# A change to a kernel

A Trainium2 kernel in Tile. Each change is traced through the code before it is run; then its result is given, and at the end why.

## The inputs

From the reference program:

~~~python
D_MODEL = 1024
BATCH = 1
SEQ = 1024
DEPTH = 2
N_EVEN = (DEPTH + 1) // 2
N_ODD = DEPTH // 2
CONV_WIDTH = D_MODEL // 2
CONV_KERNEL = 31
SSM_WIDTH = D_MODEL // 2
SSM_GROUP = 16
SSM_GROUPS = SSM_WIDTH // SSM_GROUP
SSM_STATE = 64
EVEN_IN = 3 * CONV_WIDTH + 2 * SSM_WIDTH
EVEN_MIX = CONV_WIDTH + SSM_WIDTH
ATTN_HEAD_DIM = 128
ATTN_PATTERNS = ((128, 1), (512, 4), (2048, 16))
N_PATTERNS = len(ATTN_PATTERNS)
HEADS_PER_PATTERN = D_MODEL // ATTN_HEAD_DIM
ATTN_QKV = N_PATTERNS * HEADS_PER_PATTERN * ATTN_HEAD_DIM
ATTN_WIDTH = HEADS_PER_PATTERN * ATTN_HEAD_DIM
ODD_IN = 3 * ATTN_QKV + ATTN_WIDTH
ATTN_SCALE = ATTN_HEAD_DIM ** -0.5
ROPE_THETA = 10000.0
EPS = 1e-6
NEG_INF = -1e30
kernel_name = "hybrid_conv_s5_dilated_attn_trunk"
~~~

The reference program's inputs, by name, type and shape:

~~~text
x: float32 [1, 1024, 1024]
c: float32 [1, 1024]
positions: int32 [1, 1024]
mod_w: float32 [2, 1024, 3072]
mod_b: float32 [2, 3072]
norm_w: float32 [2, 1024]
even_w_in: float32 [1, 1024, 2560]
conv_dw_w: float32 [1, 31, 512]
conv_dw_b: float32 [1, 512]
conv_ln_w: float32 [1, 512]
conv_ln_b: float32 [1, 512]
ssm_lam_re: float32 [1, 32, 64]
ssm_lam_im: float32 [1, 32, 64]
ssm_log_dt: float32 [1, 32]
ssm_b_re: float32 [1, 32, 64, 16]
ssm_b_im: float32 [1, 32, 64, 16]
ssm_c_re: float32 [1, 32, 16, 64]
ssm_c_im: float32 [1, 32, 16, 64]
ssm_d: float32 [1, 512]
ssm_glu_w: float32 [1, 512, 512]
ssm_glu_b: float32 [1, 512]
even_w_out: float32 [1, 1024, 1024]
attn_w_in: float32 [1, 1024, 10240]
attn_q_norm_w: float32 [1, 128]
attn_k_norm_w: float32 [1, 128]
attn_w_out: float32 [1, 1024, 1024]
~~~

## The kernel

This version passes the check below. Parts that the changes do not touch are left out, as marked.

~~~python
import math
from contextlib import ExitStack, contextmanager
import numpy as np
import concourse.bass as bass
import concourse.tile as tile
from concourse import mybir
F32 = mybir.dt.float32
F32R = mybir.dt.float32r
I32 = mybir.dt.int32
AF = mybir.ActivationFunctionType
ALU = mybir.AluOpType
AX = mybir.AxisListType
PSUM = bass.MemoryType.PSUM
DRAM = bass.MemoryType.DRAM
EPS = 1e-6
MAGIC = 12582912.0
NEG = -1e30
TURN = 6.2831845
_COLS = {}
def _cols():
    if not _COLS:
        o = 0
        for name, n in (("norm_w", 16), ("mod_b", 48), ("conv_b", 4), ("ln_w", 4),
                        ("ln_b", 4), ("glu_b", 4), ("d_skip", 4), ("lam_re", 16), ("lam_im", 16),
                        ("log_dt", 16), ("c_re", 256), ("c_im", 256),
                        ("hsel", 16), ("csel", 8), ("chunk", 128)):
            _COLS[name] = (o, n)
            o += n
        _COLS["_"] = (o, 0)
    return _COLS
_COLS1 = {}
# ... lines 32 to 38 stand in the diff
    return _COLS1
def split_parts(v, bits, n):
    out = []
    for i in range(n - 1):
        e = math.floor(math.log2(abs(v)))
        q = 2.0 ** (e - bits + 1)
        p = round(v / q) * q
        out.append(p)
        v -= p
    out.append(float(np.float32(v)))
    return out
MODS = ((0, 16), (0, 20), (1, 8), (1, 12), (1, 0), (1, 4), (1, 16), (1, 20))
class Trunk:
    def __init__(self, ctx, tc, I, out, stop0=False):
        self.ctx, self.tc, self.nc, self.I, self.out = ctx, tc, tc.nc, I, out
        self.stop0 = stop0
        self.seq = {}
        nc = self.nc
        self.consts = ctx.enter_context(tc.tile_pool(name="consts", bufs=1))
        self.up = ctx.enter_context(tc.tile_pool(name="up", bufs=1))
        self.dram = ctx.enter_context(tc.tile_pool(name="dram", bufs=1, space=DRAM))
    def u(self, name, dt=F32, shape=None, tag="u"):
        t = self.up.tile([128, 1024], dt, tag=tag, name=name, bufs={"u": 20, "cv": 5, "mw": 1}[tag])
        shape = shape or [128, 1024]
        n = math.prod(shape[1:])
        t = t[:, 0:n]
        if len(shape) == 2:
            return t
        d = {f"a{i}": v for i, v in enumerate(shape[1:])}
# ... lines 68 to 77 left out
    def prep(self):
# ... lines 79 to 82 left out
        self.c0 = self.cx0.enter_context(self.tc.tile_pool(name="c0", bufs=1))
# ... lines 84 to 90 left out
        self.P = {k: self.pk[:, o:o + m] for k, (o, m) in cols.items() if k != "_"}
# ... lines 92 to 114 left out
        self.sd = self.dram.tile([8, 32, 128], F32, name="sd")
# ... lines 116 to 119 left out
    def exp_acc(self, pool, y, shape, nm):
        nc = self.nc
        v = nc.vector
        t = lambda s, dt=F32: pool.tile(shape, dt, tag="ex" + s, name=nm + s, bufs=2 if s == "r" else 1)
# ... lines 124 to 137 left out
        for i, m in enumerate((n1, n)):
# ... lines 139 to 157 left out
    def rsqrt_parts(self, pool, ps, w, nm, out, scale=1.0, tag="e"):
# ... lines 159 to 161 left out
        nc.scalar.activation(out, ps, AF.Abs_reciprocal_sqrt, scale=scale, bias=self.eps)
        nc.vector.tensor_scalar(v, ps, scale, EPS, ALU.mult, ALU.add)
# ... lines 164 to 172 left out
    def split(self, hi, lo, src, heng="scalar", leng="vector"):
        nc = self.nc
        if heng == "scalar":
            nc.scalar.activation(hi, src, AF.Copy)
        else:
            getattr(nc, heng).tensor_copy(hi, src)
        getattr(nc, leng).tensor_tensor(lo, src, hi.bitcast(F32), op=ALU.subtract)
    def affine(self, hi, lo, x, g, rs, sh, eng="vector"):
        nc = self.nc
        nc.vector.scalar_tensor_tensor(x, x, g, rs, ALU.mult, ALU.mult)
        nc.scalar.activation(hi, x, AF.Identity, bias=sh)
        self.rest(lo, x, sh, hi, eng)
    def rest(self, lo, x, sh, hi, eng):
        nc = self.nc
        if eng == "vector":
            nc.vector.scalar_tensor_tensor(lo, x, sh, hi.bitcast(F32), ALU.add, ALU.subtract)
        else:
            nc.gpsimd.tensor_scalar(x, x, sh, None, ALU.add)
            nc.gpsimd.tensor_tensor(lo, x, hi.bitcast(F32), op=ALU.subtract)
    def mm3(self, ps, lh, ll, rh, rl, first, last):
        mm = self.nc.tensor.matmul
        mm(ps, lhsT=lh, rhs=rh, start=first, stop=False)
        mm(ps, lhsT=lh, rhs=rl, start=False, stop=False)
        mm(ps, lhsT=ll, rhs=rh, start=False, stop=last)
    def dot_c(self, out, w, c):
        self.nc.vector.tensor_tensor_reduce(out=w, in0=w, in1=self.cb[:, c], scale=1.0, scalar=0.0, op0=ALU.mult,
# ... lines 199 to 207 left out
    def mod_dots(self):
# ... lines 209 to 211 left out
        halves = [(layer, m, i) for layer, m0 in MODS for m in range(m0, m0 + 4) for i in range(2)]
# ... lines 213 to 218 left out
        for n, (layer, m, i) in enumerate(halves):
# ... lines 220 to 222 left out
            self.dot_c(h[:, n % 8 // 2, i:i + 1], w[n % 3], slice(512 * i, 512 * i + 512))
# ... lines 224 to 234 left out
    def layer0(self):
        nc, tc, I = self.nc, self.tc, self.I
        with self.cx0 as cx:
# ... lines 238 to 241 left out
            S = self.S = self.u
            def ps(name, shape=None, tag="ps"):
                return pp.tile(shape or [128, 512], F32, tag=tag, name=name, bufs=3)
            def pm(name, shape=None):
                return ps(name, shape, "pm")
            def pc(name):
                return pp.tile([128, 2, 512], F32, tag="pc", name=name, bufs=1)
            def E(name):
# ... lines 250 to 257 left out
            def fetch_w(j, src, kt):
                raws[j] = wp.tile([128, kt, 128], F32, tag="raw", name=f"wr{j}", bufs=3)
                nc.sync.dma_start(raws[j].rearrange("p k n -> p (k n)"), src)
            def split_w(j):
                raw = raws.pop(j)
                hi = wp.tile(list(raw.shape), F32R, tag="wh", name=f"wh{j}")
                lo = wp.tile(list(raw.shape), F32R, tag="wl", name=f"wl{j}")
# ... lines 265 to 275 left out
            with tc.tile_pool(name="start", bufs=8) as sp, order:
                mw, xk, wu, sq = {}, [], [], {}
                hh, hl = [], []
                st = [pm("st0"), pm("st1")]
                H = lambda h: slice(h * 512, h * 512 + 512)
                with self.prio(-500000):
                    for k in range(8):
                        xk.append(S(f"x{k}", tag="u" if k < 3 else "cv"))
                        nc.sync.dma_start(xk[k], I["x"][:, k])
                def squares(k, base=None):
                    for h in range(2):
                        q = E(f"sq{k}_{h}") if base is None else sp.tile([128, 512], F32, tag="sq", name=f"sq{k}_{h}",
# ... lines 288 to 290 left out
                def add(k):
                    for h in range(2):
                        nc.vector.tensor_tensor(sq[k, h], sq[k, h], sq[k + 1, h], op=ALU.add)
                        nc.tensor.matmul(st[h], lhsT=self.ones, rhs=sq[k, h], start=(k == 0), stop=False)
# ... lines 295 to 300 left out
                def split_u(k):
# ... lines 302 to 306 left out
                    raw = raws.pop(("u", k))
                    wu.extend((hi[:, i], lo[:, i]) for i in range(2))
                    if k:
                        nc.scalar.activation(hi, raw, AF.Copy)
# ... lines 311 to 316 left out
                def mods(m):
                    c = self.mod[0][m]
                    self.dot_c(c, mw[m], slice(0, 1024))
                    nc.vector.tensor_tensor(c, c, self.mod_bias(0, m), op=ALU.add)
                    self.mod_scale(m)
                def shift(m):
                    w = mw[m].rearrange("p (k n) -> p k n", k=8)
                    for k in range(8):
                        nc.tensor.matmul(sh[:, m % 2, m:m + 1], lhsT=w[:, k], rhs=self.ccol[:, k:k + 1],
                                         start=(k == 0), stop=(k == 7))
                def shift_add(m):
                    nc.vector.tensor_tensor(self.mod[0][m], sh[:, m % 2, m:m + 1], self.mod_bias(0, m), op=ALU.add)
# ... lines 329 to 352 left out
                for h in range(2):
                    nc.scalar.activation(self.cb[:, H(h)], cp[:, h], AF.Copy, scale=1024.0)
# ... lines 355 to 359 left out
                for h in range(2):
                    for k in (6, 7):
                        nc.tensor.matmul(st[h], lhsT=self.ones, rhs=sq[k, h], start=False, stop=(k == 7))
                rsb = sp.tile([128, 1024], F32, name="rsb", bufs=1)
                self.csel = self.c0.tile([128, 8], F32, name="csel")
                sh = pc("sh")
                pu, place = self.ssm_u_psum(ps, pm)
                for k in range(8):
                    hh.append(self.u(f"h0h{k}", F32R))
                    hl.append(self.u(f"h0l{k}", F32R))
                    if k == 0:
                        parts = [self.rsqrt_parts(ep, st[h], 512, f"rs{h}", rsb[:, H(h)]) for h in range(2)]
# ... lines 372 to 402 left out
                nc.vector.tensor_copy(self.csel, self.P["csel"])
# ... lines 404 to 442 left out
            def at(t, fn, *a):
                side.setdefault(t, []).append(lambda: fn(*a))
# ... lines 445 to 468 left out
            for j, t in enumerate((21, 22, 23, 24)):
# ... lines 470 to 478 left out
            def ln_center(b, i):
                mu = ln[b]["mu"]
                q = []
                for j in (2 * i, 2 * i + 1):
                    x = cutb(acc[j], b)
                    nc.vector.scalar_tensor_tensor(x, short(mu), -2.0, x, ALU.mult, ALU.add)
                    q.append(E(f"lq{b}{j}"))
# ... lines 486 to 492 left out
            def ln_rsqrt(b):
                ln[b]["y"] = self.rsqrt(ep, ln[b]["va"], 512, f"lr{b}", E(f"lr{b}"), 2.0)
            def ln_norm(b, js):
                for j in js:
                    x = cutb(acc[j], b)
                    nc.vector.tensor_tensor(x, x, short(ln[b]["y"]), op=ALU.mult)
                    nc.scalar.activation(x, x, AF.Silu, scale=self.P["ln_w"][:, j:j + 1],
                                         bias=self.P["ln_b"][:, j:j + 1])
# ... lines 501 to 519 left out
            def out_s(j, b):
                yc[4 + j][b] = (gb, ga)[b].tile([128, 2, 512], F32R, tag="g", name=f"yc{4 + j}_{b}")
                y = cutb(ysg[j], b)
                nc.vector.tensor_tensor(y, y, short(zs.pop((j, b))), op=ALU.mult)
# ... lines 524 to 534 left out
            def evac(key, h, p):
# ... lines 536 to 539 left out
                elif key in (4, 5, 6, 7):
                    sg[h] = E(f"sg{h}")
                    nc.scalar.activation(short(sg[h]), late(p), AF.Sigmoid)
                elif key in (0, 1, 2, 3):
                    if h == 0:
                        at_[key] = S(f"at{key}", tag="cv")
# ... lines 546 to 549 left out
                elif key in (16, 17, 18, 19):
                    t = E("z")
# ... lines 552 to 558 left out
                else:
                    m, s = int(key[1]), slice(h * 512, (h + 1) * 512)
                    t = E(f"gs{m}_{h}")
                    nc.scalar.activation(t, p, AF.Sigmoid, bias=self.P["glu_b"][:, m:m + 1])
                    nc.vector.tensor_tensor(ysg[m][:, s], ysg[m][:, s], t, op=ALU.mult)
            done = None
            for t in range(42):
# ... lines 566 to 571 left out
                for fn in side.pop(t, ()):
                    fn()
                p = ps(f"p{key}_{h}")
                hi, lo = wt[key]
                s = slice(h * 512, (h + 1) * 512)
# ... lines 577 to 588 left out
            def fetch_x(m, b):
                with self.prio(-100000):
                    xr[m, b] = self.u(f"xr{m}_{b}", shape=[128, 512], tag="cv")
                    nc.sync.dma_start(xr[m, b], I["xp"][m][:, b * 512:b * 512 + 512])
            def residual(p, m, b):
                x = self.x1
                if m % 2 == 0:
                    x[m // 2] = S(f"x1_{m}_{b}", shape=[128, 2, 512])
                x = x[m // 2][:, m % 2]
                nc.vector.scalar_tensor_tensor(x, p, self.mod[0][16 + m], xr.pop((m, b)), ALU.mult, ALU.add)
                if m == 0:
                    self.q1 = self.u(f"xq{b}", shape=[128, 512], tag="cv")
                    nc.scalar.activation(self.q1, x, AF.Square)
                else:
                    q = E(f"xq{m}{b}")
# ... lines 604 to 606 left out
            st = {}
            x0 = []
            def stat():
# ... lines 610 to 612 left out
                st["r"] = self.u("rs10", shape=[128, 512], tag="cv")
                self.rsqrt(ep, p, 512, "rs10", st["r"])
            def hidden(k):
                h = self.h1[k][0] = self.u(f"h1_{k}_0", F32R, [128, 2, 512])
                self.affine(h[:, 0], h[:, 1], x0[k // 2][:, k % 2], self.g[1][k], st["r"], self.mod[1][k],
# ... lines 618 to 625 left out
            for i in range(21, len(seq)):
# ... lines 627 to 632 left out
                for fn in side.pop(t, ()):
                    fn()
                whole = len(key) == 2
                if whole or key[2] == "b":
                    po[m] = (ps if (m % 2 if whole else m < 3) else pm)(f"po{key}")
                if whole or key[2] == "a":
                    fetch_x(m, b)
                ks = range(8) if whole else (range(4) if key[2] == "a" else range(4, 8))
                hi, lo = wt[key]
                for n, k in enumerate(ks):
                    self.mm3(po[m], hi[:, n], lo[:, n], yc[k][b][:, 0], yc[k][b][:, 1],
                             n == 0 and (whole or key[2] == "b"), n == len(ks) - 1 and (whole or key[2] == "a"))
# ... lines 645 to 650 left out
    def first_slabs(self):
# ... lines 652 to 654 left out
        with self.prio(-150000):
            for i in range(4):
                raw = self.u(f"fr{i}", shape=[128, 2, 384])
# ... lines 658 to 660 left out
    def conv(self, j, at, pc, acc):
# ... lines 662 to 665 left out
        U = self.u(f"Uc{j}", shape=[128, 8, 128], tag="cv")
        nc.sync.dma_start(U, self.Cd[j].rearrange("g h t c -> (h t) g c"))
        yield
        sh = [128, 10, 8, 8]
        sel = self.csel.unsqueeze(1).unsqueeze(3).to_broadcast(sh)
        tp = taps.rearrange("p g d t -> p (g d) t")
        M = []
        def weights(n):
            M.append(self.wp.tile(sh, F32, tag="cm", name=f"cm{j}{n}"))
            nc.vector.tensor_tensor(M[n], sel, tp[:, 10 * n:10 * n + 10].unsqueeze(2).to_broadcast(sh), op=ALU.mult)
        def products(n):
            for d in range(5):
                for o in range(2):
                    for i in range(2):
                        r, c = slice(64 * i, 64 * i + 64), slice(64 * o, 64 * o + 64)
                        nc.tensor.matmul(p[c, i, n, d:128], lhsT=M[n][r, 5 * o + d].rearrange("p h t -> p (h t)"),
                                         rhs=U[r, 2 * n + o, 0:128 - d], start=(d == 0), stop=(d == 4),
                                         tile_position=(64 * i, 64 * o))
# ... lines 684 to 694 left out
        Y = self.u(f"Yc{j}", shape=[128, 2, 4, 128], tag="cv")
        for i in range(2):
            nc.scalar.activation(Y[:, i], p[:, i], AF.Copy)
# ... lines 698 to 703 left out
        nc.vector.tensor_scalar(a, a, self.P["conv_b"][:, j:j + 1], None, ALU.add)
    def rope_tables(self):
# ... lines 706 to 708 left out
        nc.vector.tensor_tensor(x, self.posf.unsqueeze(2).to_broadcast([128, 8, 64]),
                                self.inv.unsqueeze(1).to_broadcast([128, 8, 64]), op=ALU.mult)
# ... lines 711 to 714 left out
    def layer1(self):
        nc, tc, I = self.nc, self.tc, self.I
        v, gp, sc, pe = nc.vector, nc.gpsimd, nc.scalar, nc.tensor
        SC = 128.0 ** -0.5
        NW = 6
        with ExitStack() as cx:
            cp = cx.enter_context(tc.tile_pool(name="c1", bufs=1, reuse_waits="tile"))
            w2 = cx.enter_context(tc.tile_pool(name="w2", bufs=2, reuse_waits="tile"))
            rp = cx.enter_context(tc.tile_pool(name="raw1", bufs=3, reuse_waits="tile"))
            qp = cx.enter_context(tc.tile_pool(name="qkv", bufs=3, reuse_waits="tile"))
            ap_ = cx.enter_context(tc.tile_pool(name="att", bufs=2, reuse_waits="tile"))
            pj = cx.enter_context(tc.tile_pool(name="pj", bufs=3, space=PSUM, reuse_waits="tile"))
            pt = cx.enter_context(tc.tile_pool(name="pt", bufs=2, space=PSUM, reuse_waits="tile"))
            psS = cx.enter_context(tc.tile_pool(name="psS", bufs=1, space=PSUM, reuse_waits="tile"))
# ... lines 729 to 731 left out
            P = {k: pk[:, o:o + m] for k, (o, m) in _cols1().items() if k != "_"}
# ... lines 733 to 752 left out
            jobs, box = {}, {}
            def at(step, order, fn, *a):
                jobs.setdefault(step, []).append((order, len(jobs.get(step, [])), lambda: fn(*a)))
            def run_jobs(step):
                for _, _, fn in sorted(jobs.pop(step, []), key=lambda x: x[:2]):
                    fn()
            slabs = self.slabs
            def load(key):
                if key[0] == "o":
                    shape, src = [128, 4, 128], I["wo1"][key[1]].rearrange("p (k n) -> p k n", n=128)
                    src = src[:, 4 * key[2]:4 * key[2] + 4]
                else:
                    ci, i = key
                    h, g, _ = chunks[ci]
                    if g < 3:
                        shape, src = [128, 2, 384], I["wqkv"][h, g, :, 2 * i:2 * i + 2]
                    else:
                        shape, src = [128, 4, 128], I["wz"][h].rearrange("p (k n) -> p k n", n=128)[:, 4 * i:4 * i + 4]
                slabs[key] = rp.tile(shape, F32, tag="raw", name="raw")
                nc.sync.dma_start(slabs[key], src)
            def split(key):
                raw = slabs[key]
                pool = self.w1 if turn[key] % NW < 4 else w2
                hi, lo = (pool.tile(list(raw.shape), F32R, tag=t, name=t) for t in ("wh", "wl"))
                self.split(hi, lo, raw)
                slabs[key] = (hi, lo)
            order = [(ci, i) for ci, c in enumerate(chunks) for i in range(4 if c[1] < 3 else 2)]
            when, last = [], []
            for n, (ci, i) in enumerate(order):
# ... lines 782 to 799 left out
            turn = {key: n for n, key in enumerate(order)}
            def stat1():
                box["st"] = psS.tile([128, 512], F32, tag="S", name="st")
                pe.matmul(box["st"], lhsT=self.ones, rhs=self.q1, start=True, stop=True)
            def stat2():
                box["rs"] = self.u("rs11", shape=[128, 512], tag="cv")
                self.rsqrt(ap_, box.pop("st"), 512, "rs11", box["rs"], tag="E")
            early = (3, 5, 7)
            def hidden0(k):
                x = self.x1[k // 2][:, k % 2]
                sc.activation(x, x, AF.Copy, scale=self.g[1][k])
            def hidden1(k):
                x = self.x1[k // 2][:, k % 2]
                h = self.h1[k][1] = self.u(f"h1_{k}_1", F32R, [128, 2, 512])
                if k in early:
                    gp.tensor_tensor(x, x, box["rs"], op=ALU.mult)
                else:
                    v.scalar_tensor_tensor(x, x, self.g[1][k], box["rs"], ALU.mult, ALU.mult)
                sc.activation(h[:, 0], x, AF.Identity, bias=self.mod[1][k])
            def hidden2(k):
                h = self.h1[k][1]
                self.rest(h[:, 1], self.x1[k // 2][:, k % 2], self.mod[1][k], h[:, 0], "vector")
            at(0, 40, stat1)
            for k in early:
                at(0, 41, hidden0, k)
            at(1, 1, stat2)
            for k in range(8):
                at(3 + k // 2, 1 + k, hidden1, k)
                at(4 + k // 2, k, hidden2, k)
            for n, key in enumerate(order):
                if n < 4:
                    continue
                at(when[n], 5 + n * 1e-3, split, key)
                at(when[n - 3] if n > 6 else -1, 5 + (n - 3) * 1e-3 + 5e-4, load, key)
            qT, kT, vT, st, sz, Os, nat = {}, {}, {}, {}, {}, {}, {}
            def post1(key, p):
                sq = ap_.tile([128, 2, 128], F32, tag="sq", name="sq", bufs=1)
                ss = ap_.tile([128, 2], F32, tag="ss", name="ss")
                for i in range(2):
                    sc.activation(sq[:, i], p[:, i * 128:(i + 1) * 128], AF.Square, accum_out=ss[:, i:i + 1])
# ... lines 840 to 846 stand in the diff
            def spread(key):
                h, _, (r, b) = key
                if r == 0:
                    nat["v", h, b] = qp.tile([128, 4, 128], F32, tag="vn", name="vn", bufs=2)
                vn = nat["v", h, b]
                src = vT.pop(key)
# ... lines 853 to 858 stand in the diff
                for i, w in enumerate((P["qw"], P["kw"])):
                    v.scalar_tensor_tensor(u[:, i].rearrange("p a b -> p (a b)"), p[:, i * 128:(i + 1) * 128],
                                           ss[:, i:i + 1], w, ALU.mult, ALU.mult)
                B = ap_.tile([128, 2, 2, 64], F32, tag="B", name="B", bufs=1)
                f = lambda x: x.rearrange("p a b c -> p (a b) c")
                gp.tensor_tensor(f(B), f(u), sin[:, ti].unsqueeze(1).to_broadcast([128, 4, 64]), op=ALU.mult)
                box["u", key] = u, B
            def post3(key, ti):
                u, B = box[("u", key)]
                A = ap_.tile([128, 2, 2, 64], F32, tag="A", name="A", bufs=1)
                f = lambda x: x.rearrange("p a b c -> p (a b) c")
                v.tensor_tensor(f(A), f(u), cos[:, ti].unsqueeze(1).to_broadcast([128, 4, 64]), op=ALU.mult)
                v.tensor_tensor(u[:, :, 0], A[:, :, 0], B[:, :, 1], op=ALU.subtract)
                v.tensor_tensor(u[:, :, 1], A[:, :, 1], B[:, :, 0], op=ALU.add)
            def trans1(key):
                u, _ = box.pop(("u", key))
                tp = pt.tile([128, 256], F32, tag="t", name="tqk")
                for i in range(2):
                    pe.transpose(tp[:, i * 128:(i + 1) * 128], u[:, i].rearrange("p a b -> p (a b)"), self.ident)
                box["t", key] = tp
            def trans2(key):
                h, g, (r, b) = key
                tp = box.pop(("t", key))
                if g == 0:
                    if r == 0:
                        nat["qk", h, b] = qp.tile([128, 2, 4, 4, 32], F32, tag="qk", name="qk0", bufs=3)
                    out = nat["qk", h, b][:, :, :, r]
                    tp = tp.rearrange("p (i c s) -> p i c s", i=2, c=4)
                elif g == 1:
                    if (r % 2, b) == (0, 0):
# ... lines 889 to 897 stand in the diff
                    v.tensor_copy(out, tp)
                if g == 0 and r == 3:
                    for c in range(4):
                        qT[h, 0, 4 * b + c], kT[h, 0, 4 * b + c] = (
                            nat["qk", h, b][:, i, c].rearrange("p r s -> p (r s)") for i in range(2))
            def stats(h):
                if h not in st:
                    st[h] = ap_.tile([128, 32], F32, tag="st", name=f"st{h}")
                return st[h]
            def unit(kind, t):
                if kind == 0:
                    return ([(0, t - 1)] if t else []) + [(0, t)]
                r, b = t
                if b == 0:
                    return [(1, (r, 0)), (2, (r, 0))]
# ... lines 913 to 922 stand in the diff
                w = ps.shape[1]
# ... lines 924 to 951 stand in the diff
                return ((h, 0, t // 4), t % 4, 4) if kind == 0 else ((h, 1, t[0]), t[1], 2)
            def pv1(h, kind, t):
                key, i, n = okey(h, kind, t)
                PT = box.pop(("P", h, kind, t))
                if i == 0:
                    opsum[key] = psO.tile([128, n, 128], F32, tag="O", name="O")
                ks = unit(kind, t)
                for j, (g, kt) in enumerate(ks):
                    pe.matmul(opsum[key][:, i], lhsT=vT[h, g, kt], rhs=PT[:, j * 128:(j + 1) * 128], start=(j == 0),
                              stop=(j == len(ks) - 1))
            def pv2(h, kind, t):
                key, i, n = okey(h, kind, t)
                if i < n - 1:
                    return
                O = opsum.pop(key)
                if (h, kind) not in Os:
                    Os[h, kind] = self.u(f"O{h}_{kind}", tag="cv")
                o = Os[h, kind]
                if kind == 0:
                    b = t // 4
# ... lines 972 to 988 stand in the diff
                        nc.sync.dma_start(R[4 * b:4 * b + 4, i].rearrange("p (c s) -> p c s", c=4),
                                          sd[8 * i + 4 * b:8 * i + 4 * b + 4].rearrange("c (r s) -> r c s", r=4))
                nc.sync.dma_start(R[:, 2:4], sd[16:32].rearrange("(i x) n -> x i n", i=2))
                rows[h] = R
            def merge3(h):
                R = rows[h]
                M = ap_.tile([8, 128], F32, tag="M", name="M", bufs=1)
                v.tensor_tensor(M, R[:, 0], R[:, 2], op=ALU.max)
                D = ap_.tile([8, 2, 128], F32, tag="D", name="D", bufs=1)
                v.tensor_tensor(D[:, 0], R[:, 0], M, op=ALU.subtract)
                v.tensor_tensor(D[:, 1], R[:, 2], M, op=ALU.subtract)
                sc.activation(D, D, AF.Exp)
                rows[h] = R, M, D
            def merge4(h):
                R, M, D = rows[h]
                W = R[:, 0::2]
                v.tensor_tensor(W[:, 0], D[:, 0], R[:, 1], op=ALU.mult)
                v.tensor_tensor(W[:, 1], D[:, 1], R[:, 3], op=ALU.mult)
                v.tensor_tensor(M, W[:, 0], W[:, 1], op=ALU.add)
                v.reciprocal(M, M)
                v.tensor_tensor(D, D, M.unsqueeze(1).to_broadcast([8, 2, 128]), op=ALU.mult)
                nc.sync.dma_start(self.ad[h].rearrange("i x n -> x i n"), D)
                for i in range(2):
                    a = self.u(f"al{h}_{i}")
                    nc.sync.dma_start(a, self.ad[h, i].rearrange("(o x) n -> o (x n)", o=1).to_broadcast([128, 1024]))
                    rows[h, i] = a
            def merge5(h, i, b):
                s = slice(b * 512, b * 512 + 512)
# ... lines 1017 to 1026 left out
            def zpost1(h, i, p):
                if i == 0:
                    sz[h] = self.u(f"sz{h}")
                th = ap_.tile([128, 512], F32, tag="E", name="th")
                sc.activation(th, p, AF.Tanh, scale=0.5)
                box["th", h, i] = th
            def zpost2(h, i, p):
                v.scalar_tensor_tensor(sz[h][:, i * 512:(i + 1) * 512], box.pop(("th", h, i)), 1.0, p,
                                       ALU.add, ALU.mult)
            def project(ci, t, half, p):
                h, g, _ = chunks[ci]
                for k in range(4 * half, 4 * half + 4):
                    if g < 3:
                        hi, lo = slabs[ci, k // 2]
                        wh, wl = hi[:, k % 2], lo[:, k % 2]
                        a = self.h1[k][t[1]][:, :, t[0] * 128:t[0] * 128 + 128]
                        self.mm3(p, a[:, 0], a[:, 1], wh, wl, k == 0, k == 7)
                    else:
                        hi, lo = slabs[ci, k // 4]
                        self.mm3(p, hi[:, k % 4], lo[:, k % 4], self.h1[k][t][:, 0], self.h1[k][t][:, 1],
                                 k == 0, k == 7)
            def follow(e, h, g, t, p, end):
                if g == 3:
                    at(e, 50 if h < 7 else 1, zpost1, h, t, p)
                    at(*((e + 1, 50) if h < 7 else (e, 2)), zpost2, h, t, p)
                    return
                ti = 4 * t[1] + t[0]
                key = (h, g, t)
                at(e, 50, post1, key, p)
                at(e + 1, 30, post2, key, p, ti)
                at(e + 2, 30, post3, key, ti)
                at(e + 4, 40, trans1, key)
# ... lines 1059 to 1064 stand in the diff
                        return
                    units_ = [(e + 2 * c, (h, 0, 4 * t[1] + c)) for c in range(4)]
                else:
                    units_ = [(e, (h, 1, t))]
                for w, uk in units_:
                    at(w + 6, 30, scores1, *uk)
                    at(w + 7, 25, scores2, *uk)
                    at(w + 9, 20, ptrans1, *uk)
                    at(w + 10, 10, ptrans2, *uk)
                    at(w + 11, 10, pv1, *uk)
                    at(w + 12, 10, pv2, *uk)
                if g == 2 and end:
                    at(e + 8, 60, merge1, h)
                    at(e + 9, 20, merge2, h)
                    at(e + (14 if h < 7 else 12), 20, merge3, h)
                    at(e + (15 if h < 7 else 13), 20, merge4, h)
                    for i in range(4):
                        for b in range(2):
                            if h < 7:
                                w = e + 20 + 2 * i + b if h < 6 or i < 3 else nsteps - 3 + b
                            else:
                                w = nsteps + 7 + 2 * b + i // 2
# ... lines 1087 to 1092 left out
            def split_o(h, bs=(0, 1)):
                if bs[0] == 0:
                    box["o", h] = self.u(f"oh{h}", F32R), self.u(f"ol{h}", F32R)
                x = oo[h] if h < 6 else Os[h, 0]
                s = slice(bs[0] * 512, bs[-1] * 512 + 512)
                self.split(*(a[:, s] for a in box["o", h]), x[:, s])
            def add(n, h, first, last):
                m, b = units[n]
                s = slice(b * 512, b * 512 + 512)
                if first:
                    pool, tag = ((pj, "pj"), (pj, "pj"), (pj, "pj"), (psO, "O"), (psO, "O"), (psS, "S"))[n % 6]
                    op[n] = pool.tile([128, 512], F32, tag=tag, name="po")
                hi, lo = slabs["o", m, h // 4]
                oh, ol = box["o", h]
                self.mm3(op[n], hi[:, h % 4], lo[:, h % 4], oh[:, s], ol[:, s], first, last)
            def fetch_x(n):
                m, b = units[n]
                xr[n] = ap_.tile([128, 512], F32, tag=("E", "PT")[n % 2], name="xr")
# ... lines 1111 to 1118 left out
            for ci, (h, g, tiles) in enumerate(chunks):
# ... lines 1120 to 1154 left out
    def ssm_dt(self):
        nc, P, cp = self.nc, self.P, self.c0
# ... lines 1157 to 1160 left out
        self.dt = self.exp_acc(cp, P["log_dt"], [128, 16], "edt")
    def ssm_angle(self):
        self.th, self.thn = self.t16("th"), self.t16("thn")
        self.nc.vector.tensor_tensor(self.th, self.P["lam_im"], self.dt, op=ALU.mult)
        self.reduce_angle(self.th, self.thn)
    def ssm_phasor(self):
# ... lines 1167 to 1169 left out
        nc.scalar.activation(self.tab, co[:, 0:1], AF.Abs_reciprocal_sqrt, scale=0.0, bias=1.0)
        nc.vector.tensor_tensor(self.lrdt, self.P["lam_re"], self.dt, op=ALU.mult)
        self.mag = self.exp_acc(self.c0, self.lrdt, [128, 16], "emg")
    def ssm_powers(self):
        nc, P, cp, t16 = self.nc, self.P, self.c0, self.t16
# ... lines 1175 to 1179 left out
        tm = [cp.tile([128, 4, 16], F32, name=f"pt{i}") for i in range(2)]
# ... lines 1181 to 1186 left out
        def cmul(o, n, a, b):
            sh = [128, n, 16]
            br, bi = pr[:, b:b + 1].to_broadcast(sh), pi[:, b:b + 1].to_broadcast(sh)
# ... lines 1190 to 1205 left out
        den, nr, kr, ki, t0 = t16("den"), t16("nr"), t16("kr"), t16("ki"), t16("kt")
        self.kr, self.ki = kr, ki
        lr, li, ar, ai = P["lam_re"], P["lam_im"], pr[:, 1], pi[:, 1]
# ... lines 1209 to 1252 left out
    def ssm_params(self):
        nc, P = self.nc, self.P
# ... lines 1255 to 1261 left out
        sh = [128, 16, 16]
        bbr, bbi = cp.tile(sh, F32, name="bbr"), cp.tile(sh, F32, name="bbi")
# ... lines 1264 to 1267 left out
        self.cre = P["c_re"].rearrange("p (g h) -> p g h", h=16)
        self.cim = P["c_im"].rearrange("p (g h) -> p g h", h=16)
        krb = kr.unsqueeze(2).to_broadcast(sh)
        kib = ki.unsqueeze(2).to_broadcast(sh)
        tb = self.ep.tile(sh, F32, tag="e", name="tb")
# ... lines 1273 to 1286 left out
    def ssm_u_psum(self, ps, pm):
        p = {(j, h): (ps if 2 * j + h < 3 else pm)(f"pu{j}_{h}") for j in range(3) for h in range(2)}
        mm = self.nc.tensor.matmul
        def place(k, h, w, hi, lo):
            f = [slice(j * 128, j * 128 + 128) for j in range(3)]
# ... lines 1292 to 1298 left out
    def ssm_u(self, j, p):
        nc = self.nc
        ut = self.S(f"ut{j}", shape=[128, 8, 128], tag="cv")
        for h in range(2):
            nc.scalar.activation(ut[:, :, h * 64:(h + 1) * 64], p[j, h].rearrange("p (c t) -> p t c", t=8),
                                 AF.Copy)
        nc.sync.dma_start(self.Ud[j].rearrange("g h t c -> (g h) t c"), ut)
        U = self.S(f"U{j}", shape=[128, 8, 128])
        nc.sync.dma_start(U, self.Ud[j].rearrange("g h t c -> (h t) g c"))
        return U
    def ssm_quarter(self, j, us, ps, ysg):
        nc, S = self.nc, self.S
        def L(name, tag, shape, bufs=1):
            return self.sp.tile(shape, F32, tag=tag, name=name, bufs=bufs)
        gp, v = nc.gpsimd, nc.vector
        qs = slice(4 * j, 4 * j + 4)
        sh = [128, 4, 8, 16]
        HC = L(f"HC{j}", "HC", [128, 2, 4, 8, 16], 2)
        tt = L(f"HT{j}", "t2", sh, 3)
        prb = self.pr[:, 0:8].rearrange("p t g -> p g t")[:, qs].unsqueeze(3).to_broadcast(sh)
        pib = self.pi[:, 0:8].rearrange("p t g -> p g t")[:, qs].unsqueeze(3).to_broadcast(sh)
        crb = self.cre[:, qs].unsqueeze(2).to_broadcast(sh)
        cib = self.cim[:, qs].unsqueeze(2).to_broadcast(sh)
# ... lines 1322 to 1329 left out
        for i, b in enumerate((self.bbr, self.bbi)):
            gp.tensor_copy(bd[0:64, :, i, 0:16], b[0:64, qs])
            gp.tensor_copy(bd[64:128, :, i, 16:32], b[64:128, qs])
        sh = [128, 4, 16, 8]
        G = [L(f"G{j}{i}", "t2", sh, 3) for i in range(2)]
        tg = L(f"GS{j}", "t2", sh, 3)
        br = self.bbr[:, qs].unsqueeze(3).to_broadcast(sh)
        bi = self.bbi[:, qs].unsqueeze(3).to_broadcast(sh)
        pr7 = self.prr.rearrange("p t g -> p g t")[:, qs].unsqueeze(2).to_broadcast(sh)
        pi7 = self.pir.rearrange("p t g -> p g t")[:, qs].unsqueeze(2).to_broadcast(sh)
# ... lines 1340 to 1346 left out
        pk = ps(f"pk{j}", [128, 128])
        for q in range(4):
            for i in range(2):
                nc.tensor.matmul(pk[32 * q:32 * q + 32], lhsT=bd[:, q, i],
                                 rhs=HC[:, i, q].rearrange("p t h -> p (t h)"), start=(i == 0), stop=(i == 1),
                                 tile_position=(0, 32 * q))
        kp = self.kpad[0]
        v.tensor_copy(kp[:, 112:240], pk)
        v.scalar_tensor_tensor(kp[:, 112:128], self.P["hsel"], self.P["d_skip"][:, j:j + 1], kp[:, 112:128],
# ... lines 1356 to 1363 left out
        for i in range(2):
            pg = ps(f"pgt{j}{i}")
# ... lines 1366 to 1368 left out
            nc.scalar.activation(GT[:, i], pg.rearrange("p (q n) -> p q n", q=4), AF.Copy)
        yield
        T = L(f"T{j}", "T", [128, 2, 4, 128])
        n = self.ep.tile([128, 512], F32, tag="e", name=f"TS{j}").rearrange("p (q n) -> p q n", q=4)
        sh = [128, 4, 128]
        y = T[:, 0]
        v.tensor_tensor(y, self.P["chunk"].unsqueeze(1).to_broadcast(sh), self.t8[:, qs].unsqueeze(2).to_broadcast(sh),
# ... lines 1376 to 1378 left out
        nc.scalar.activation(T[:, 1], n, AF.Sin, scale=-TURN)
        nc.scalar.activation(y, n, AF.Abs)
        nc.scalar.activation(y, y, AF.Sin, scale=-TURN, bias=self.quarter)
        yield
        U = us[j]
        sr, si = ps(f"sr{j}"), ps(f"si{j}")
        for g in range(8):
            q, o = g // 2, 64 * (g % 2)
            for i, s in enumerate((sr, si)):
# ... lines 1388 to 1399 left out
        for i in range(2):
            yield
            for q in range(4):
                v.tensor_tensor_scan(W[:, i, q], self.m8[:, 4 * j + q:4 * j + q + 1].to_broadcast([128, 128]),
                                     V[:, i, q], 0.0, ALU.mult, ALU.add)
        yield
        X = L(f"X{j}", "X", [128, 2, 4, 128])
        v.memset(X[:, :, :, 0:1], 0.0)
        xs = X[:, :, :, 1:128]
# ... lines 1409 to 1417 left out
        py = [ps(f"py{j}{b}") for b in range(2)]
        for q in range(4):
# ... lines 1420 to 1422 left out
            for i in range(2):
                for b in range(2):
                    o = 64 * b
                    nc.tensor.matmul(d[b], lhsT=HC[o:o + 64, i, q].rearrange("p t h -> p (t h)"),
                                     rhs=X[o:o + 64, i, q], start=False, stop=(i == 1))
        for b in range(2):
            nc.scalar.activation(Y[:, b::2], py[b].rearrange("p (g c) -> p g c", g=4), AF.Copy)
        for t in range(8):
            nc.sync.dma_start(self.Yd[j][:, :, t].rearrange("g h c -> h g c"), Y[16 * t:16 * t + 16])
        yt = S(f"yt{j}", shape=[128, 8, 128])
# ... lines 1433 to 1436 left out
def p_order():
    p = np.arange(1024)
    tok = p // 512 * 512 + p // 32 % 4 * 128 + p % 32 * 4 + p // 128 % 4
    n = np.arange(128)
    return tok, n % 32 * 4 + n // 32
def lay_out(inp):
    a = {k: np.asarray(v) for k, v in inp.items()}
    f = np.float32
    tok, loc = p_order()
    col = lambda v: np.ascontiguousarray(v.reshape(-1, 128).T)
    pair = lambda v: v.reshape(16, 2, 64, -1).transpose(1, 2, 0, 3).reshape(128, -1)
    n = _cols()["_"][0]
    pk = np.zeros((128, n), f)
    pk1 = np.zeros((128, _cols1()["_"][0]), f)
    def put(name, v):
        c, t = (_cols(), pk) if name in _cols() else (_cols1(), pk1)
        o, m = c[name]
        t[:, o:o + m] = v
    put("norm_w", np.concatenate([col(a["norm_w"][i]) for i in range(2)], 1))
    put("mod_b", np.concatenate([col(a["mod_b"][i]) for i in range(2)], 1))
    put("conv_b", col(a["conv_dw_b"][0]))
    put("ln_w", col(a["conv_ln_w"][0]))
    put("ln_b", col(a["conv_ln_b"][0]))
    put("glu_b", col(a["ssm_glu_b"][0]))
    put("d_skip", col(a["ssm_d"][0]))
    put("lam_re", pair(a["ssm_lam_re"][0]))
    put("lam_im", pair(a["ssm_lam_im"][0]))
    put("log_dt", pair(np.repeat(a["ssm_log_dt"][0][:, None], 64, 1)))
    put("c_re", pair(a["ssm_c_re"][0].transpose(0, 2, 1)))
    put("c_im", pair(a["ssm_c_im"][0].transpose(0, 2, 1)))
    put("hsel", (np.arange(128)[:, None] % 16 == np.arange(16)[None]).astype(f))
    put("chunk", np.broadcast_to(np.arange(128), (128, 128)))
    put("csel", (np.arange(128)[:, None] // 8 % 8 == np.arange(8)[None]).astype(f))
    put("qw", np.broadcast_to(a["attn_q_norm_w"][0], (128, 128)))
    put("kw", np.broadcast_to(a["attn_k_norm_w"][0], (128, 128)))
    inv = np.ascontiguousarray(np.broadcast_to((10000.0 ** (-np.arange(0, 128, 2) / 128.0)).astype(f), (128, 64)))
    neg = lambda ok: np.where(ok, f(0), f(NEG))
# ... lines 1474 to 1482 stand in the diff
    w = a["attn_w_in"][0].reshape(8, 128, 10240)
    qkv = w[:, :, :9216].reshape(8, 128, 3, 3, 8, 128).transpose(4, 3, 1, 0, 2, 5)
    pos = a["positions"][0]
    post = pos[tok].reshape(8, 128).T
    tl = lambda w: w.reshape(w.shape[0] // 128, 128, -1, 128).transpose(2, 1, 0, 3)
    d = {
        "x": a["x"][0].T.reshape(8, 128, 1024).transpose(1, 0, 2),
        "xp": a["x"][0][tok].T.reshape(8, 128, 1024),
        "c": a["c"],
        "ccol": a["c"].reshape(8, 128).T,
        "shift0": a["mod_w"][0][:, :1024].reshape(8, 128, 8, 128).transpose(2, 1, 0, 3).reshape(8, 128, 1024),
        "taps": taps.reshape(4, 8, 128, 40).transpose(0, 2, 1, 3),
        "pos": post,
        "inv": inv,
        "pack": pk,
        "b": np.concatenate([pair(a["ssm_b_re"][0]), pair(a["ssm_b_im"][0])], 1),
        "pack1": pk1,
        "ident": np.eye(128, dtype=f),
        "mod_w": a["mod_w"].transpose(0, 2, 1).reshape(2, 24, 128, 1024),
        "w0": tl(a["even_w_in"][0]).reshape(20, 128, 1024),
        "wu": a["even_w_in"][0][:, 1536:1920].reshape(4, 2, 128, 384).transpose(0, 2, 1, 3).reshape(4, 128, 768),
        "glu_w": tl(a["ssm_glu_w"][0]).reshape(4, 128, 512),
# ... lines 1505 to 1509 left out
    return {k: np.ascontiguousarray(v) for k, v in d.items()}
def kernel(**inputs):
# ... lines 1512 to 1515 left out
    for name, a in lay_out(inputs).items():
        arrays[f"in_{name}"] = a
        aps[name] = nc.dram_tensor(f"in_{name}", a.shape, mybir.dt.from_np(a.dtype), kind="ExternalInput").ap()
    out = nc.dram_tensor("out", (8, 128, 1024), F32, kind="ExternalOutput").ap()
# ... lines 1520 to 1525 left out
    got = np.empty((1, 1024, 1024), np.float32)
    got[0, p_order()[0]] = np.asarray(r).reshape(1024, 1024).T
    return got
~~~

## The check

Each version is built for the chip and then run in the instruction-level simulator with its race detector on. The run must end, and the outputs must be finite and agree with the reference within bounds. A version can fail by a data race, a semaphore race, a deadlock, NaN or inf, wrong values, a read of memory that it has not written, or a refusal by the build. The simulator fills memory that was never written with NaN and refuses most reads of bytes that still belong to an earlier tile. Tile gives a tile its slot at its first write; tiles of one tag take their slots in the order in which the code first writes them, while other ready work may be reordered; a deadlock over slots is found when the kernel is built.

## Change 1, to the kernel above

~~~diff
--- before.py
+++ after.py
@@ -32,7 +32,7 @@
 def _cols1():
     if not _COLS1:
         o = 0
-        for name, n in (("qw", 128), ("kw", 128), ("m0", 256), ("m12", 512)):
+        for name, n in (("qw", 128), ("kw", 128), ("m0", 256), ("m12", 320), ("m11", 160), ("grp", 4)):
             _COLS1[name] = (o, n)
             o += n
         _COLS1["_"] = (o, 0)
@@ -840,7 +840,7 @@
                 gp.tensor_scalar(ss, ss, 1.0 / 128.0, EPS, ALU.mult, ALU.add)
                 gp.tensor_tensor(ss, ss, mh, op=ALU.pow)
                 g = key[1]
-                vt = qp.tile([128, 128], F32, tag=f"v{g}", name=f"v{g}", bufs=(3, 8, 7)[g])
+                vt = qp.tile([128, 128], F32, tag=f"v{g}", name=f"v{g}", bufs=(3, 8, 2)[g])
                 sc.activation(vt, p[:, 256:384], AF.Copy)
                 vT[key] = vt
                 box["ss", key] = ss
@@ -853,6 +853,11 @@
                 for c in range(4):
                     nc.sync.dma_start(vn[32 * r:32 * r + 32, c], src[32 * c:32 * c + 32])
                     vT[h, 0, 4 * b + c] = vn[:, c]
+            def spread2(key):
+                src = vT.pop(key)
+                vT[key] = vt = qp.tile([128, 128], F32, tag="vr", name="vr", bufs=7)
+                for a in range(4):
+                    nc.sync.dma_start(vt[32 * a:32 * a + 32], src[a::4])
             def post2(key, p, ti):
                 ss = box.pop(("ss", key))
                 u = ap_.tile([128, 2, 2, 64], F32, tag="u", name="u")
@@ -889,9 +894,18 @@
                         nat["qk1"] = qp.tile([128, 4, 256], F32, tag="qk", name="qk1", bufs=3)
                     out = nat["qk1"][:, r % 2 * 2 + b]
                 else:
-                    out = qp.tile([128, 256], F32, tag="qk2", name="qk2")
+                    if b == 0:
+                        nat["qk2"] = qp.tile([128, 2, 2, 128], F32, tag="qk2", name="qk2", bufs=2)
+                    out = nat["qk2"][:, :, b]
+                    qT[key], kT[key] = out[:, 0], nat["qk2"][:, 1]
+                    v.tensor_copy(out.rearrange("p i (a s) -> p i a s", a=4),
+                                  tp.rearrange("p (i s a) -> p i a s", i=2, a=4))
+                    return
                 if g:
                     qT[key], kT[key] = out[:, 0:128], out[:, 128:256]
+                    v.tensor_copy(out[:, 0:128].rearrange("p (a s) -> p a s", a=4),
+                                  tp[:, 0:128].rearrange("p (s a) -> p a s", a=4))
+                    out, tp = out[:, 128:256], tp[:, 128:256]
                 if (h, g, b) == (0, 0, 0):
                     sc.activation(out, tp, AF.Copy)
                 else:
@@ -913,10 +927,15 @@
                 return [(1, (r, 0)), (1, (r, 1)), (2, (r, 0)), (2, (r, 1))]
             def scores1(h, kind, t):
                 ks = unit(kind, t)
-                ps = psS.tile([128, 128 * len(ks)], F32, tag="S", name="S")
-                for i, (g, kt) in enumerate(ks):
+                n = 1 + t[1] if kind else len(ks)
+                ps = psS.tile([128, 160 * n if kind else 128 * n], F32, tag="S", name="S")
+                for i, (g, kt) in enumerate(ks[0:n]):
                     pe.matmul(ps[:, i * 128:(i + 1) * 128], lhsT=qT[h, g, t], rhs=kT[h, g, kt],
                               start=True, stop=True)
+                for a in range(4 if kind else 0):
+                    x = slice(32 * a, 32 * a + 32)
+                    pe.matmul(ps[x, 128 * n:160 * n], lhsT=qT[h, 2, t][:, x], rhs=kT[h, 2, t][:, 0:n, x],
+                              start=True, stop=True, tile_position=(0, 32 * a))
                 box["S", h, kind, t] = ps
             def scores2(h, kind, t):
                 ps = box.pop(("S", h, kind, t))
@@ -924,28 +943,36 @@
                 if kind == 0:
                     mask, col = (P["m0"] if t else P["m0"][:, 128:256]), t
                 else:
-                    mask, col = P["m12"], 16 + 4 * t[1] + t[0]
-                    if t[1] == 0:
-                        mask = mask.rearrange("p (a b n) -> p a b n", a=2, b=2)[:, :, 1]
+                    mask, col = P["m12" if t[1] else "m11"], 16 + 4 * t[1] + t[0]
                 s = stats(h)
                 E = ap_.tile([128, 512], F32, tag="E", name="E")
-                cut = (lambda a: a.rearrange("p (a n) -> p a n", a=2)) if mask.ndim == 3 else lambda a: a
-                v.tensor_tensor_reduce(out=cut(E[:, 0:w]), in0=cut(ps), in1=mask, scale=SC, scalar=3.0 * NEG,
+                v.tensor_tensor_reduce(out=E[:, 0:w], in0=ps, in1=mask, scale=SC, scalar=3.0 * NEG,
                                        op0=ALU.add, op1=ALU.max, accum_out=s[:, col:col + 1])
                 nm = ap_.tile([128, 1], F32, tag="nm", name="nm")
                 v.tensor_scalar(nm, s[:, col:col + 1], -1.0, None, ALU.mult)
                 sc.activation(E[:, 0:w], E[:, 0:w], AF.Exp, bias=nm, accum_out=s[:, col + 8:col + 9])
                 box["E", h, kind, t] = E
             def ptrans1(h, kind, t):
-                E = box.pop(("E", h, kind, t))
-                tp = pt.tile([128, 512], F32, tag="t", name="tP")
-                for i in range(len(unit(kind, t))):
+                E = box["E", h, kind, t]
+                n = 1 + t[1] if kind else len(unit(kind, t))
+                tp = pt.tile([128, 128 * n], F32, tag="t", name="tP")
+                for i in range(n):
                     pe.transpose(tp[:, i * 128:(i + 1) * 128], E[:, i * 128:(i + 1) * 128], self.ident)
                 box["t", h, kind, t, 1] = tp
             def ptrans2(h, kind, t):
-                w = 128 * len(unit(kind, t))
+                E = box.pop(("E", h, kind, t))
+                tp = box.pop(("t", h, kind, t, 1))
                 PT = ap_.tile([128, 512], F32, tag="PT", name="PT")
-                sc.activation(PT[:, 0:w], box.pop(("t", h, kind, t, 1))[:, 0:w], AF.Copy)
+                w = tp.shape[1]
+                sc.activation(PT[:, 0:w], tp, AF.Copy)
+                if kind:
+                    n = 1 + t[1]
+                    sh = [128, n, 4, 32]
+                    X = ap_.tile([128, 256], F32, tag="A", name="X", bufs=1)[:, 0:w]
+                    v.tensor_tensor(X.rearrange("p (k a s) -> p k a s", k=n, a=4),
+                                    E[:, w:w + 32 * n].rearrange("p (k s) -> p k s", k=n).unsqueeze(2).to_broadcast(sh),
+                                    P["grp"].unsqueeze(1).unsqueeze(3).to_broadcast(sh), op=ALU.mult)
+                    v.transpose(PT[:, w:2 * w], X)
                 box["P", h, kind, t] = PT
             opsum = {}
             def okey(h, kind, t):
@@ -972,17 +999,22 @@
                     sc.activation(o[:, b * 512:(b + 1) * 512].rearrange("p (r c s) -> p c r s", r=4, c=4),
                                   O.rearrange("p c (r s) -> p c r s", r=4), AF.Copy)
                 else:
-                    sc.activation(o.rearrange("p (b x) -> p b x", b=2)[:, :, t[0] * 128:t[0] * 128 + 128], O, AF.Copy)
+                    o = o.rearrange("p (b x) -> p b x", b=2)[:, :, t[0] * 128:t[0] * 128 + 128]
+                    sc.activation(o.rearrange("p b (s a) -> p b s a", a=4), O.rearrange("p b (a s) -> p b s a", a=4),
+                                  AF.Copy)
             rows = {}
             def merge1(h):
                 tp = pt.tile([32, 128], F32, tag="t", name="tst")
                 pe.transpose(tp, st[h], self.ident)
                 box["st", h] = tp
             def merge2(h):
-                sT = ap_.tile([32, 128], F32, tag="sT", name="sT", bufs=1)
-                v.tensor_copy(sT, box.pop(("st", h)))
+                sT = ap_.tile([32, 2, 128], F32, tag="sT", name="sT", bufs=1)
+                tp = box.pop(("st", h))
+                v.tensor_copy(sT[:, 0], tp)
+                v.tensor_copy(sT[:, 1].rearrange("p (s a) -> p s a", a=4), tp.rearrange("p (a s) -> p s a", a=4))
                 sd = self.sd[h]
-                nc.sync.dma_start(sd, sT)
+                for i in range(2):
+                    nc.sync.dma_start(sd[16 * i:16 * i + 16], sT[16 * i:16 * i + 16, i])
                 R = ap_.tile([8, 4, 128], F32, tag="R", name="R", bufs=1)
                 for i in range(2):
                     for b in range(2):
@@ -1059,6 +1091,8 @@
                 at(e + 5, 20 if ti > 3 or h or g else -1, trans2, key)
                 if g == 1:
                     return
+                if g == 2:
+                    at(e + 2, 10, spread2, key)
                 if g == 0:
                     at(e + 2, 10, spread, key)
                     if t[0] < 3:
@@ -1474,9 +1508,12 @@
     prev, cur = loc[None] >= loc[:, None], loc[None] <= loc[:, None]
     put("m0", np.concatenate([neg(prev), neg(cur)], 1))
     n = np.arange(128)
-    p1, c1 = n[None] >= n[:, None], n[None] <= n[:, None]
-    same = n[None] % 4 == n[:, None] % 4
-    put("m12", np.concatenate([neg(p1), neg(c1), neg(same), neg(same & c1)], 1))
+    m = n % 32 * 4 + n // 32
+    p1, c1 = neg(n[None] >= m[:, None]), neg(n[None] <= m[:, None])
+    c2 = neg(np.arange(32)[None] <= (n % 32)[:, None])
+    put("m12", np.concatenate([p1, c1, np.zeros((128, 32), f), c2], 1))
+    put("m11", np.concatenate([c1, c2], 1))
+    put("grp", (n[:, None] // 32 == np.arange(4)[None]).astype(f))
     taps = np.zeros((512, 54), f)
     taps[:, 7:38] = a["conv_dw_w"][0].T[:, ::-1]
     taps = np.stack([taps[:, 7 - t:47 - t] for t in range(8)], 1)
~~~

### Trace

1. Hunks in the diff's order.
 - `_cols1`: `m12` goes 512→320, and `m11` (160) and `grp` (4) are new. The pack width goes 1024→996.
 - `post1`: tag `v2` bufs 7→2.
 - `spread2`: new; four `nc.sync` DMAs copy the v tile into tag `vr`, bufs 7.
 - `trans2`: g 2 writes a pair tile `qk2` [128,2,2,128], bufs 2, and the queries of g 1 are copied permuted.
 - `scores1`/`scores2`: PSUM tag `S` becomes 160n wide, with four column-tiled matmuls; new masks.
 - `ptrans1`/`ptrans2`: E is read one stage later, X takes tag `A`, and a DVE transpose writes the upper half of PT.
 - `pv2`: permuted evacuation. `merge2`: `sT` [32,2,128], two DMAs.
 - `follow`: `spread2` at e+2. `lay_out`: new masks.

2. Permutation. A tile of g≥1 holds sub-sequence positions 0..127. `trans2` for g 1 writes out[32a+s] = tp[4s+a] for q, while k stays in order because `out, tp` are re-bound to columns 128:256. For g 2, `"p (i s a) -> p i a s"` does the same to q and k. Partition x of a score tile is therefore query m = 4(x%32)+x//32, which matches `m = n % 32 * 4 + n // 32`. Examples: x=0→0, x=33→5, x=127→127.

3. Masks. For b=1 the columns are g 1 keys of b 0 (128), of b 1 (128), then g 2 keys of b 0 (32) and b 1 (32). `m12` = p1, c1, zeros, c2 adds up to 320 in that order. For b=0, `m11` = c1, c2 = 160. The old mask was `same` with no causal limit for the previous block, so zeros fit once only same-residue keys are scored. c2 compares s of the key with x%32: 4s+a ≤ 4s'+a exactly when s ≤ s'. It agrees.

4. `scores1`, kind 1. b=0: n=1, `ks[0:1]` is (1,(r,0)), then `ps[x, 128:160]`. b=1: n=2, `ks[0:2]` are both g 1 keys, then `ps[x, 256:320]`. 320·4 = 1280 B, inside one 2 KiB bank. `kT[h,2,t] = nat["qk2"][:, 1]` is [128,2,128]; `[:, 0:n, x]` gives [128,n,32], 32n moving columns in block order. For b=0 only block 0 is read, already written; for b=1 both are.

5. Would four `start=True` matmuls in a bank holding the g 1 scores destroy them? The Trainium skill's PSUM page says `first_mm` clears bits, not data, and every group here is a single matmul, so nothing accumulates afterwards. Output partitions 32a match `tile_position=(0, 32a)`. All use full K and so the same row tile; different column tiles may share a bank. The out AP has two dims and the rhs three, with equal counts; the Trainium skill states no rule on that. F32 with K=128, M=32 at (0,32q) already appears in `pk`.

6. `qk2` life. The allocation is at `trans2` of b=0, step e+5. With b=1 two steps later, its last read is `scores1` at e+8, and the next pair allocates at e+9. Two slots suffice if tiles come as (r,0),(r,1). The chunk list is left out. Block-outer order would have kept about five single tiles alive against the old three slots, so adjacency is implied rather than shown.

7. V path. Key partition 32a+s must hold position 4s+a: `vt[32a:32a+32] <- src[a::4]` gives src partition a+4s. The partition step is in the leading dim on both sides, so the DMA page's warning on later dims does not bite. `vT.pop(key)` at (e+2,10) follows `post1` at (e,50) and precedes `pv1` at e+11. `v2` with two slots: written e, read e+2, reused e+4. `vr`: written e+2, last read e+13 for a b=0 tile; the seventh successor writes at e+16. It fits. Tile orders PE after all four DMAs.

8. `scores2`: w = 320 or 160, and mask, ps and E have the same 2-D width. The Exp row sum counts each key once. The old -1e30 entries contributed zero, so the sum is unchanged.

9. `ptrans2`. tp has w = 128n. E[:, w:w+32n] is the g 2 part, 128:160 or 256:320. X[q, k, a, s] = E[q, k, s]·grp[q, a], nonzero only where a = q//32. `v.transpose` works on independent 32×32 blocks, as the VectorE page warns. Is that enough? The nonzero blocks sit at partition group a, column block a of each k, so transposing in place yields PT[32a+s, 128k+32a+s'], which is the full transpose; off-diagonal blocks are zero. PT columns reach 2w = 512 or 256, exactly what `pv1` reads for j=2,3 or j=1. ACT writes 0:w and DVE w:2w, with no unwritten gap. Broadcast shapes: E [128,n,1,32], grp [128,1,4,1]. Both inputs and the output are in SBUF from partition 0.

10. Slots. X shares tag `A` with bufs 1 and the same 256 floats; post3's A is read by DVE, and X ends at the transpose. The transpose also needs a `PT` slot, released by an earlier unit's `pv1`, which needs no later A. E is now held until (w+10,10) instead of (w+9,20). Units are two steps apart, so the third E at (w+11,25) comes after. A `th` at (w+9,50) may now precede that release in code; could it deadlock? The multiply reading E needs only E, `grp` and the `A` slot, none depending on `th`, so it can be scheduled first. This costs delay, not a cycle.

11. Outputs. O is [d, b, 32a+s]; `pv2` writes o at 4s+a: APs of partition plus three dims, ACT reading PSUM. `merge2`: `sT[:,1]` at 4s+a takes tp at 32a+s for all 32 rows; rows 16:32 are sent from index 1, rows 0:16 from index 0. Kind 1 columns are 16+4b+r and +8, so 16..31. All of sd's rows are written before R reads them.

12. Space. qkv: qk2 3072→4096, v2 3584→1024, vr +3584, net +2048 B. sT +512 B, pack1 -112 B. About 2.4 KiB more; the total cannot be formed from the printed lines. How `pk` is allocated (lines 729-731) is left out; a literal 1024 there would not match 996.

13. Weighing. No fault is found in index algebra, masks, lifetimes or bank use. The riskiest access is the DVE block transpose standing in for a full one; it is closed by the `grp` multiply, which makes X block-diagonal. Remaining risks are unseen: SBUF headroom, `pk`'s allocation, and the builder's view of the 3-D moving operand. The forecast is a pass.

Verdict before the run: it passes the check (chance of passing: 80 in 100).

### Result

The version deadlocked.

~~~text
DeadlockException: Deadlock detected!
Tile E_5725 (needed by I-5726, InstCustomDveAnt from kernel.py::949) is waiting for a slot of tag 'E' (without tag= or offset=, a tile's tag is its name) of pool 'att' (bufs=2); all of that tag's slots are held by E_5643, th_5696.
Tile raw_5747 (needed by I-5748, InstDMACopy from kernel.py::772) is waiting for a slot of tag 'raw' (without tag= or offset=, a tile's tag is its name) of pool 'raw1' (bufs=3); all of that tag's slots are held by raw_5634, raw_5669, raw_5715.
Tile S_5755 (needed by I-5756, InstMatmult from kernel.py::933) is waiting for a slot of tag 'S' (without tag= or offset=, a tile's tag is its name) of pool 'psS' (bufs=1); all of that tag's slots are held by S_5681.
If the tiles on a line above must be live at the same time, raise bufs= for their tag or give some of them another tag.
  line 1557, in kernel: with tile.TileContext(nc, schedule_with_timeline_sim=True) as tc, ExitStack() as ctx:
~~~

## Trying a fix

Step 10 named this meeting of `E` and `th` and wrongly dismissed it. `E_5643` and `th_5696` fill bufs=2 before `E_5725`. `S_5681` precedes `th_5696`, which puts `th` at (w+8,50). The reduce at (w+9,25) precedes both releases: `zpost2` at (w+9,50), the multiply at (w+10,10). The last read of `E` must return to (w+9,20).

~~~diff
--- before.py
+++ after.py
@@ -954,18 +954,13 @@
                 box["E", h, kind, t] = E
             def ptrans1(h, kind, t):
-                E = box["E", h, kind, t]
+                E = box.pop(("E", h, kind, t))
                 n = 1 + t[1] if kind else len(unit(kind, t))
+                w = 128 * n
                 tp = pt.tile([128, 128 * n], F32, tag="t", name="tP")
                 for i in range(n):
                     pe.transpose(tp[:, i * 128:(i + 1) * 128], E[:, i * 128:(i + 1) * 128], self.ident)
                 box["t", h, kind, t, 1] = tp
-            def ptrans2(h, kind, t):
-                E = box.pop(("E", h, kind, t))
-                tp = box.pop(("t", h, kind, t, 1))
                 PT = ap_.tile([128, 512], F32, tag="PT", name="PT")
-                w = tp.shape[1]
-                sc.activation(PT[:, 0:w], tp, AF.Copy)
                 if kind:
-                    n = 1 + t[1]
                     sh = [128, n, 4, 32]
                     X = ap_.tile([128, 256], F32, tag="A", name="X", bufs=1)[:, 0:w]
@@ -975,4 +970,8 @@
                     v.transpose(PT[:, w:2 * w], X)
                 box["P", h, kind, t] = PT
+            def ptrans2(h, kind, t):
+                tp = box.pop(("t", h, kind, t, 1))
+                w = tp.shape[1]
+                sc.activation(box["P", h, kind, t][:, 0:w], tp, AF.Copy)
             opsum = {}
             def okey(h, kind, t):
~~~

Both reads of `E` now stand at (w+9,20), before the next reduce, so one `E` slot frees whatever `th` does. X is transposed at once, ahead of `post3` at 30, so tag `A` stays free. `PT` starts up to one step earlier; the preceding unit's `pv1` at (w+9,10) comes first. No space is added. Risks are `xr` tiles sharing `PT` near the end, and faults in masks or layout that the build stop hid. Chance of passing: 77 in 100.

The patched version passed the check.

The run confirms that moving the multiply and transpose ahead of the next reduce cures the fault for the check; the patched version was not run on a chip. The exact `th` step rests on unit spacing in left-out chunk lines. "Step 10 named this meeting" is not exact: step 10 weighed a `th` at (w+9,50), written after the next reduce, and not the one at (w+8,50). "must return to (w+9,20)" is too strong: `bufs=3` for `E` or another tag for `th` could also serve, at a cost in space. A kind 1 `PT` slot is now taken earlier, which gives up some slack.

## Why change 1 failed

The rule comes from the check's statement and the message: slots of a tag go out in order of first write, and a third tile of the tag cannot be placed when both releases stay behind its first write. Before the change, the PE transposes of `ptrans1` were the last reads of E and stood in code ahead of the next unit's reduce, so one slot was freed whatever `th` did.

On a chip. The build stops while the instructions are being ordered, so no program exists and nothing reaches a chip.

The trace in hindsight. Step 10 found the right tag and the right delay, E held "until (w+10,10) instead of (w+9,20)", then tried only a `th` at (w+9,50). A `th` one step earlier was not tried, though `follow` prints `at(e, 50 ..., zpost1` and `(e + 1, 50)` for `zpost2`, which leaves it unreleased at the next reduce.

It closed with "so it can be scheduled first". That was argued for a `th` waiting for a slot: `th` is written by the scalar engine and the multiply runs on the vector engine, so the run does not contradict it for that case. In the case not tried, the blocked instruction is itself a vector instruction, with both frees behind it on its own engine. The check's statement says that other ready work may be reordered, which is no promise that it will be. "This costs delay, not a cycle" is therefore false for the tag as a whole, as the build's message shows.

Step 6 inferred tile adjacency from slot counts, which is weaker than a printed order; the runs do not contradict it. The space sum in step 12 recounts correctly: 2048 + 512 − 112 = 2448 B. Step 13 called the `grp` block transpose the riskiest access and left the `E` tag out of its remaining risks; the patched version keeps that transpose and passed.

To carry over. When a change moves a tile's last read to a later job, list every first write and last read of that tag in (step, order), for each step where another user of the tag can fall. Where `tc.manual_schedule` orders an engine, do not count on a later release overtaking a slot-blocked instruction on the same engine.
